# A change to a kernel

A Trainium2 kernel in raw Bass. Each change is traced through the code before it is run; then its result is given, and at the end why.

## The inputs

From the reference program:

~~~python
D_MODEL = 1024
BATCH = 1
SEQ = 256
DEPTH = 2
GRID_W = 64
CTX_LEN = 256
RMS_EPS = 1e-6
N_MOD = 9
FFN_HIDDEN = 2816
GM_GROUPS = 4
GM_WIDTH = 512
GM_CHUNK = 128
DN_HEADS = 4
DN_HEAD_DIM = 128
DN_WIDTH = DN_HEADS * DN_HEAD_DIM
DN_CONV = 5
DN_CHUNK = 64
MLA_HEADS = 8
MLA_NOPE = 64
MLA_ROPE = 32
MLA_QK = MLA_NOPE + MLA_ROPE
MLA_V = 64
MLA_WIDTH = MLA_HEADS * MLA_V
MLA_Q_LORA = 384
MLA_KV_LORA = 256
Q_BLOCK = 128
ROPE_BASE = 10000.0
N_BRANCH = 3
IN_SPLITS = (2 * GM_WIDTH, 3 * DN_WIDTH, DN_WIDTH, 4 * DN_HEADS, MLA_Q_LORA, MLA_KV_LORA + MLA_ROPE, N_BRANCH * D_MODEL)
IN_WIDTH = sum(IN_SPLITS)
kernel_name = 'hybrid_gmlp_deltanet_mla_prefix_dit'
_drawn_inputs = setup_inputs
def setup_inputs(seed: int = 0) -> dict:
    key = jax.random.key(seed)
    keys = iter(jax.random.split(key, 48))
    f32 = jnp.float32
    L, D = DEPTH, D_MODEL
    def nrm(shape, scale):
        return jax.random.normal(next(keys), shape, f32) * scale
    def gain(shape):
        return 1.0 + 0.05 * jax.random.normal(next(keys), shape, f32)
    dt = jnp.exp(jax.random.uniform(next(keys), (L, 2, DN_HEADS), f32, math.log(1e-3), math.log(1e-1)))
    a_log = jnp.log(jax.random.uniform(next(keys), (L, 2, DN_HEADS), f32, 1.0, 16.0))
    return {
        'x': nrm((BATCH, SEQ, D), 1.0),
        'c': nrm((BATCH, D), 1.0),
        'ctx': nrm((BATCH, CTX_LEN, D), 1.0),
        'c_ctx': nrm((D,), 1.0),
        'ada_w': nrm((L, D, N_MOD * D), D ** -0.5),
        'ada_b': nrm((L, N_MOD * D), 0.02),
        'ffn1_norm': gain((L, D)),
        'ffn1_w_gu': nrm((L, D, 2 * FFN_HIDDEN), D ** -0.5),
        'ffn1_w_down': nrm((L, FFN_HIDDEN, D), FFN_HIDDEN ** -0.5),
        'mix_norm': gain((L, D)),
        'w_in': nrm((L, D, IN_WIDTH), D ** -0.5),
        'gm_ln': gain((L, GM_WIDTH)),
        'gm_ws': nrm((L, GM_GROUPS, GM_CHUNK, GM_CHUNK), GM_CHUNK ** -0.5),
        'gm_bs': 1.0 + nrm((L, GM_GROUPS, GM_CHUNK), 0.1),
        'dn_conv': nrm((L, DN_CONV, 3 * DN_WIDTH), DN_CONV ** -0.5),
        'dn_a_log': a_log,
        'dn_dt_bias': jnp.log(jnp.expm1(dt)),
        'dn_out_norm': gain((L, DN_HEAD_DIM)),
        'mla_q_norm': gain((L, MLA_Q_LORA)),
        'mla_w_uq': nrm((L, MLA_Q_LORA, MLA_HEADS * MLA_QK), MLA_Q_LORA ** -0.5),
        'mla_kv_norm': gain((L, MLA_KV_LORA)),
        'mla_w_ukv': nrm((L, MLA_KV_LORA, MLA_HEADS * (MLA_NOPE + MLA_V)), MLA_KV_LORA ** -0.5),
        'mla_qk_norm_q': gain((L, MLA_QK)),
        'mla_qk_norm_k': gain((L, MLA_QK)),
        'w_branch_gm': nrm((L, GM_WIDTH, D), GM_WIDTH ** -0.5),
        'w_branch_dn': nrm((L, DN_WIDTH, D), DN_WIDTH ** -0.5),
        'w_branch_mla': nrm((L, MLA_WIDTH, D), MLA_WIDTH ** -0.5),
        'w_out': nrm((L, D, D), D ** -0.5),
        'ffn2_norm': gain((L, D)),
        'ffn2_w_gu': nrm((L, D, 2 * FFN_HIDDEN), D ** -0.5),
        'ffn2_w_down': nrm((L, FFN_HIDDEN, D), FFN_HIDDEN ** -0.5),
    }
def setup_inputs(seed=0):
    import zlib
    import numpy as np
    out = dict(_drawn_inputs(seed))
    spreads = {}
    factors = {'gm_ln': 3.185,
     'dn_out_norm': 3.54,
     'mla_q_norm': 8.0,
     'mla_kv_norm': 7.604,
     'mla_qk_norm_q': 8.0,
     'mla_qk_norm_k': 8.0}
    for name, (base, spread) in spreads.items():
        noise = np.random.default_rng([zlib.crc32(name.encode()), seed]).standard_normal(out[name].shape)
        drawn = base * np.exp(spread * noise) if base else spread * noise
        out[name] = jnp.asarray(drawn.astype(out[name].dtype))
    for name, factor in factors.items():
        out[name] = (out[name] * factor).astype(out[name].dtype)
    return out
~~~

## The kernel

This version passes the check below. Parts that the changes do not touch are left out, as marked.

~~~python
from contextlib import ExitStack
import numpy as np
import concourse.bass as bass
from concourse import mybir
F32 = mybir.dt.float32
F32R = mybir.dt.float32r
ACT = mybir.ActivationFunctionType
ALU = mybir.AluOpType
AX = mybir.AxisListType
P = 128
D = 1024
DC = D // P
SEQ = 256
CTX = 256
T = SEQ + CTX
DEPTH = 2
FFN = 2816
FC = FFN // P
EPS = 1e-6
GMW = 512
GMC = GMW // P
HEADS = 4
MH = 8
NOPE = 64
ROPE = 32
QK = NOPE + ROPE
LQ = 384
LKV = 256
GRID_W = 64
LEVELS = 7
UNIT = 256
PANEL = 8 * UNIT
RING = 3
HALF = PANEL // 2
HALVES = 3
ADA_PANELS = 36
ADA_FIRST = 8
ADA_PAIR = 2
PAR = {}
# ... lines 40 to 45 left out
NPAR = _at
CST = {}
# ... lines 48 to 52 left out
NCST = _at
def constants():
    c = np.zeros((P, NCST), np.float32)
    def put(name, a, rows=slice(0, P)):
        at, n = CST[name]
        c[rows, at:at + n] = a.reshape(a.shape[0], n)
# ... lines 59 to 93 left out
    def rows(w, cols):
        w = w[:, cols]
        return w.reshape(w.shape[0] // P, P, w.shape[1]).transpose(1, 0, 2)
    def half(a):
        if pending:
            out.append(np.concatenate([pending.pop(), a.reshape(P, -1)], axis=1))
        else:
            pending.append(a.reshape(P, -1))
    def put(*parts):
        assert not pending
        panel = np.zeros((P, PANEL), np.float32)
        at = 0
        for part in parts:
            flat = part.reshape(P, -1)
            panel[:, at:at + flat.shape[1]] = flat
            at += flat.shape[1]
        out.append(panel)
    def chunk(w, c0):
        a = rows(w, slice(c0, c0 + P))
        full = np.zeros((P, 8, P), np.float32)
        full[:, :a.shape[1], :a.shape[2]] = a
        half(full)
    def std(w, c0):
        chunk(w, c0)
        chunk(w, c0 + P)
    def ada_half(l, n):
        p, part = divmod(n, 2)
        half(rows(inp["ada_w"][l][part * 512:(part + 1) * 512], slice(p * UNIT, (p + 1) * UNIT)))
    def ada(l, p):
        ada_half(l, 2 * p)
        ada_half(l, 2 * p + 1)
# ... lines 125 to 194 left out
    def feat(v):
        return v.reshape(-1, P).T
    for l in range(DEPTH):
        def put(name, a, rows=slice(0, P)):
            at, n = PAR[name]
            out[rows, l, at:at + n] = a.reshape(a.shape[0], n)
# ... lines 201 to 212 left out
def modulation_params(inp):
    both = [np.concatenate([inp["ada_b"][l], inp["ffn1_norm"][l], inp["mix_norm"][l], inp["ffn2_norm"][l]])
            for l in range(DEPTH)]
    return np.stack(both).reshape(DEPTH, 96, P).transpose(2, 0, 1)
def panel_kinds():
    out, start = ["split"] * ADA_FIRST, {}
    def ffn(l, f, carry):
        start[l, "gu", f] = len(out)
        out.extend(["split"] * (FC // 2 * (2 + ADA_PAIR * carry)))
        start[l, "down", f] = len(out)
        out.extend(["split"] * (12 + 6 * carry))
# ... lines 224 to 237 left out
KINDS, START = panel_kinds()
N_PANELS = len(KINDS)
def product_owners():
    number, owner = {}, []
    def add(key, who):
        number[key] = len(owner)
        owner.append(who)
# ... lines 245 to 292 left out
def backbone(nc, wts, par_d, cst_d, mod_d, x_d, c_d, out_d, dbg=None):
    number, owner, counts = product_owners()
    split_before = np.cumsum([0] + [k != "raw" for k in KINDS]).tolist()
    with ExitStack() as ctx:
        def sb(name, shape, dt=F32):
            return ctx.enter_context(nc.sbuf_tensor(name, shape, dt))
        def sem(name):
            return ctx.enter_context(nc.semaphore(name))
# ... lines 301 to 317 left out
        SLOT = T * 4
        ARENA = 48 * SLOT
        base = -(-nc.sbuf_base // 32) * 32
        sb("arena", [P, 48 * T])
        def at(name, slot, n, dt=F32):
            return nc.alloc_sbuf_tensor_at(name, [P, n, T], dt, offset=base + slot * SLOT)
# ... lines 324 to 330 left out
        def view(at, n, w=T):
            return work[:, at * T:at * T + n * w].rearrange("p (n w) -> p n w", w=w)
# ... lines 333 to 348 left out
        S = view(16, 2)
        E = view(18, 2)
        EG = view(20, 2)
        att = view(22, 2)
        mt = view(24, 2)
        ml = view(26, 2)
        X = view(28, 2)
        XT = view(30, 2)
        Y = view(32, 2)
        gB = view(34, 2)
        vnew, nwT, kd, kg = mt, X, Y, gB
        vT = view(32, 2)
        acc = view(30, 2)
        CONV = 16 * T
# ... lines 363 to 385 left out
        bank = [ctx.enter_context(nc.psum_tensor(f"bank{i}", [P, 512], F32)) for i in range(8)]
        def C(name, rows=slice(0, P)):
            at, n = CST[name]
            return cst[rows, at:at + n]
        def par_of(name, a=0, b=None, rows=slice(0, P)):
            at, n = PAR[name]
            return par[rows, at + a:at + (n if b is None else b)]
        ident, ones = C("ident"), C("ones")
        tail = slice(NOPE, QK)
        def heads(ap):
            return ap.rearrange("p (h c) -> p h c", h=HEADS)
        cond_in = sem("cond_in")
        inputs_in = sem("inputs_in")
# ... lines 399 to 443 left out
        att_pt = sem("att_pt")
        att_o = sem("att_o")
        att_y = sem("att_y")
        conv_done = sem("conv_done")
        conv_silu = sem("conv_silu")
        tok_t = sem("tok_t")
        tok_c = sem("tok_c")
        dt_ready = sem("dt_ready")
        dt_ln = sem("dt_ln")
        g_ready = sem("g_ready")
        dpe = [sem(f"delta_product{d}") for d in range(2)]
        dact = [sem(f"delta_act{d}") for d in range(2)]
        ddve = [sem(f"delta_dve{d}") for d in range(2)]
        dpool = [sem(f"delta_pool{d}") for d in range(2)]
        decays_spread = [sem(f"decays_spread{d}") for d in range(2)]
        m_ready = sem("m_ready")
        yb_ready = sem("yb_ready")
        eps_ready = sem("eps_ready")
        act_step = sem("act_step")
        dve_step = sem("dve_step")
        pool_step = sem("pool_step")
        out_done = sem("out_done")
        ATT = [0, 4 * MH]
        S_BANKS = (0, 1, 4, 5)
        class Steps:
            def __init__(self, eng, s):
                self.eng, self.s, self.n = eng, s, 0
            def __call__(self, ins):
                ins.then_inc(self.s, 1)
                self.n += 1
                return self.n
            def wait(self, n=None):
                self.eng.wait_ge(self.s, self.n if n is None else n)
        def unit_plan():
            plan, n, m = {}, 0, 0
            def add(key, k):
                nonlocal n, m
                plan[key] = (n, m, k)
                n += 1
                m += k
# ... lines 484 to 498 left out
        def width(l):
            return T if l + 1 < DEPTH else SEQ
        def halves(nt):
            return [(0, slice(0, SEQ)), (1, slice(SEQ, T))][:nt // SEQ]
        def count_after(q, who):
            return counts[who][q + 1]
        def wait_drained(eng, key):
            q = number[key] if isinstance(key, tuple) else key
            eng.wait_ge(drained[owner[q]], count_after(q, owner[q]))
        def wait_product(eng, key):
            eng.wait_ge(prod, number[key] + 1)
        def bank_of(key):
            return bank[number[key] % 4]
        ORDER = [[2, 3, 0, 1], [3, 2, 1, 0]]
        D_PE, D_ACT, D_DVE, D_POOL = 18, 11, 16, 6
        block = ctx.enter_context(nc.Block())
        def half_source(slot, part):
            at = slot * PANEL + part * HALF
            return ring[:, at:at + HALF]
        class Splits:
            def __init__(self, one):
                self.one, self.n, self.r, self.per = one, 0, 0, 0
            def next(self, count=1):
                for _ in range(count):
                    while self.n < N_PANELS and KINDS[self.n] == "raw":
                        self.n += 1
                    if self.n >= N_PANELS:
                        return
                    self.one(self.n, split_before[self.n], self.r, self.per)
                    self.n += 1
            def past(self, start, half):
                self.upto(START[start] + half // 2 + 2)
            def upto(self, n):
                while self.n < min(n, N_PANELS):
                    if KINDS[self.n] == "raw":
                        self.n += 1
                    else:
                        self.next()
# ... lines 537 to 559 left out
            sp.wait_ge(out_done, 16 * DC)
        @block.gpsimd
        def _(pool):
            pool.memset(eps, EPS).then_inc(eps_ready, 1)
            pool.wait_ge(inputs_in, 16 * (DC + 2))
            for l in range(DEPTH):
                pool.wait_ge(att_y, ATT[l] + width(l) // P * MH)
                for a in (0, 258):
                    last = pool.memset(convin[:, :, :, a:a + 2], 0.0)
                last.then_inc(pads, 1)
                for j in range(4):
                    it = l * 4 + j
                    for n in range(1, LEVELS):
                        for d in range(2):
                            if n == 1:
                                pool.wait_ge(ddve[d], it * D_DVE + 4)
                            elif n == 2:
                                pool.wait_ge(ddve[d], it * D_DVE + 5)
                            else:
                                pool.wait_ge(dpe[d], it * D_PE + 2 + 2 * (n - 2))
                            dst = (ml if n % 2 == 0 else E)[:, d, :]
                            mask = C("level")[:, n * P:(n + 1) * P].unsqueeze(1).to_broadcast([P, HEADS, P])
                            pool.tensor_tensor(heads(dst), heads(mt[:, d, :]), mask, ALU.mult).then_inc(dpool[d], 1)
        @block.scalar
        def _(act):
            step = Steps(act, act_step)
            def round_panel(n, sb, r, per):
                for part in range(2):
                    b = 2 * sb + part
                    if part == 0:
                        act.wait_ge(panel_in[n % RING], 16 * (n // RING + 1) + r * (16 * per // RING))
                    if b >= HALVES:
                        act.wait_ge(half_used, b - HALVES + 1 + r * (2 * per))
                    act.activation(w_hi[:, b % HALVES, :], half_source(n % RING, part), ACT.Copy).then_inc(hi_ready, 1)
            splits = Splits(round_panel)
            def ada_copy(l, p, r=0, per=0):
                g = ADA_PANELS * l + p
                act.wait_ge(ada_product, g + 1 + r * per)
                if g:
                    act.wait_ge(ada_done, g + r * per)
                act.activation(ada_rows[:, :], bank[6][0:4, 0:UNIT], ACT.Copy).then_inc(ada_copied, 1)
            def square(key, k, src, rows=slice(0, P), w=T, buf=sq):
                n, m, _ = units[key]
                m += k
                if m >= 4:
                    act.wait_ge(summed, m - 3)
                act.activation(buf[rows, m % 4, 0:w], src, ACT.Square).then_inc(squares, 1)
            def root(key, size, w=T, rows=slice(0, P)):
                n, m, k = units[key]
                act.wait_ge(summed, m + k)
                if n >= 2:
                    act.wait_ge(scaled, n - 1)
                act.activation(rt[rows, n % 2, 0:w], bank[4 + n % 2][rows, 0:w], ACT.Sqrt, bias=eps[rows, :],
                               scale=1.0 / size).then_inc(roots, 1)
# ... lines 614 to 630 left out
            def ffn(l, f, w, carry):
# ... lines 632 to 636 left out
                def pair(i, loop=None):
                    r = 0 if loop is None else loop
                    more = r * body
                    def rounded(c):
                        act.wait_ge(drained["v"], v0 + 2 * i + c + 1 + 2 * more)
                        dst = flat[:, bass.ds(more * (2 * T) + (2 * i + c) * T, w)] if loop is not None else h_hi[:, 2 * i + c, 0:w]
                        act.activation(dst, sg[:, c, 0:w], ACT.Copy).then_inc(hidden_rounded, 1)
                    def gate(c):
                        act.wait_ge(prod, q0 + 1 + 4 * i + c + 4 * more)
                        if i:
                            act.wait_ge(hidden_ready, h0 + 2 * i + c - 1 + 2 * more)
                        act.activation(sg[:, c, 0:w], bank[(q0 + c) % 4][:, 0:w], ACT.Silu).then_inc(drained["a"], 1)
# ... lines 649 to 700 left out
            for l in range(DEPTH):
# ... lines 702 to 768 left out
                for i in range(nt * MH + 2):
                    if i < nt * MH:
# ... lines 771 to 774 left out
                        if a >= 4:
                            act.wait_ge(att_t, a - 3)
                        act.activation(pr[:, s, keys], bank[S_BANKS[s]][:, keys], ACT.Exp,
                                       scale=QK ** -0.5, bias=nb[:, s:s + 1],
                                       accum_out=rs[:, s:s + 1]).then_inc(att_exp, 1)
# ... lines 780 to 788 left out
                act.wait_ge(par_in, 16 * (l + 1))
                act.activation(t1, t1, ACT.Exp, scale=-1.0)
                act.activation(beta, gab[:, :, 8:16], ACT.Exp, scale=-1.0)
                step(act.activation(expa, par_of("a_log"), ACT.Exp))
                step.wait()
                act.activation(t1, t1, ACT.Ln, bias=ones[:, 0:1]).then_inc(dt_ln, 1)
                def conv_in(c):
                    key = (l, "qkv", c)
                    if c % 2 == 0:
                        splits.upto(START[l, "qkv"] + c // 2 + 2)
                    wait_product(act, key)
                    if 12 * l + c >= 3:
                        act.wait_ge(conv_done, 12 * l + c - 2)
                    act.activation(convin[:, c % 3, :, 2:258],
                                   bank_of(key)[:, :].rearrange("p (s w) -> p s w", s=2),
                                   ACT.Copy).then_inc(drained["a"], 1)
                def conv_out(c):
                    act.wait_ge(conv_done, 12 * l + c + 1)
                    dst = qT[:, c, :] if c < 4 else kT[:, c - 4, :] if c < 8 else vT[:, c % 2, :]
                    if c >= 10:
                        act.wait_ge(tok_t, 8 * l + c - 9)
                    act.activation(dst, acc[:, c % 2, :], ACT.Silu).then_inc(conv_silu, 1)
                def tok_copy(i):
                    act.wait_ge(tok_t, 8 * l + i + 1)
                    dst = (vtok if i < 4 else ktok)[:, :, (i % 4) * P:(i % 4 + 1) * P]
                    act.activation(dst, bank[6][:, :].rearrange("p (t c) -> p t c", t=4),
                                   ACT.Copy).then_inc(tok_c, 1)
                conv_in(0)
# ... lines 817 to 828 left out
                    if i > 0:
                        root((l, "qk", i - 1), 1.0)
                    if 2 <= i <= 5:
                        tok_copy(2 + i)
                    if i >= 5:
                        c = i - 5
                        if c == 1:
                            splits.upto(START[l, "z"] + 2)
                        elif c == 3:
                            splits.upto(START[l, "z"] + 3)
                        wait_product(act, (l, "z", c))
                        act.activation(sq[:, c, 0:w], bank_of((l, "z", c))[:, 0:w], ACT.Silu).then_inc(drained["a"], 1)
                for j in range(4):
                    it = l * 4 + j
                    for d in range(2):
                        A = bank[3 * d]
                        act.wait_ge(ddve[d], it * D_DVE + 1)
                        act.activation(E[:, d, :], E[:, d, :], ACT.Exp).then_inc(dact[d], 1)
                        act.activation(EG[:, d, :], A[:, :], ACT.Exp).then_inc(dact[d], 1)
                        act.wait_ge(ddve[d], it * D_DVE + 2)
                        act.activation(egam[:, d, :], gamc[:, d, :], ACT.Exp)
                        act.activation(kds[:, d, :], kds[:, d, :], ACT.Exp).then_inc(dact[d], 1)
                    for n in range(LEVELS):
                        for d in range(2):
                            act.wait_ge(dpe[d], it * D_PE + (3 if n == 0 else 2 + 2 * n))
                            act.activation((X if n == 0 else Y)[:, d, :], bank[3 * d][:, :],
                                           ACT.Copy).then_inc(dact[d], 1)
                    for d in range(2):
                        act.wait_ge(dpe[d], it * D_PE + 16)
                        act.activation(nwT[:, d, :], bank[3 * d][:, :], ACT.Copy, scale=-1.0).then_inc(dact[d], 1)
                for d in range(2):
                    act.wait_ge(ddve[d], (l * 4 + 4) * D_DVE)
                for i in range(4):
                    square((l, "o", i), 0, yb[:, i, 0:w], w=w, buf=o_sq)
                for i in range(4):
# ... lines 864 to 890 left out
        def _(pe):
            class Weights:
                def __init__(self):
                    self.n, self.part, self.r, self.per = 0, 0, 0, 0
                    self.release, self.left, self.following = None, None, None
                    self.unreported, self.owed, self.count = 0, 0, 0
                def raw(self):
                    n = self.n
                    assert KINDS[n] == "raw"
                    pe.wait_ge(panel_in[n % RING], 16 * (n // RING + 1))
                    self.n += 1
                    self.left, self.release = self.release, None
                    self.following = n % RING
                    self.owed = 0
                    return ring[:, n % RING * PANEL:(n % RING + 1) * PANEL]
# ... lines 906 to 922 left out
                def both(self):
                    assert self.part == 0
                    first = self.half()
                    left, owed = self.left, self.owed
                    second = self.half()
                    self.left, self.owed, self.unreported = left, owed, 2
                    return first, second
                def used(self, ins):
                    self.count += 1
                    if self.left is not None:
                        ins.then_inc(panel_left[self.left], 1)
                        self.left = None
                    elif self.owed and self.count > 1:
                        ins.then_inc(half_used, 1)
                        self.owed -= 1
                    if self.following is not None:
                        self.release, self.following = self.following, None
                    return ins
            weights = Weights()
            def free_bank(key):
                q = number[key]
                if q >= 4:
                    wait_drained(pe, q - 4)
            def product(out, parts, signal):
                for n, (lhsT, rhs) in enumerate(parts):
                    last = weights.used(pe.matmul(out, lhsT, rhs, start=n == 0, stop=n == len(parts) - 1))
                if signal is not None:
                    last.then_inc(signal, 1)
            def split_matmul(out, lhs, rhs, start, stop):
                for n, (a, b) in enumerate(((0, 0), (1, 0), (0, 1))):
                    last = weights.used(pe.matmul(out, lhs[a], rhs[b], start=start and n == 0, stop=stop and n == 2))
                return last
            def ada_turn(l, p, r=0, per=0):
                pe.wait_ge(ada_copied, ADA_PANELS * l + p + 1 + r * per)
                for c in range(2):
                    at = 2 * (2 * p + c)
                    out = bank[7][:, at:at + 2] if isinstance(r, int) else bank[7][:, bass.ds(r * (4 * per) + at, 2)]
                    last = pe.matmul(out, ada_rows[:, c * P:(c + 1) * P], C("fold", slice(0, 4)), start=True,
                                     stop=True)
                last.then_inc(ada_done, 1)
# ... lines 963 to 976 left out
            def sums(key, w=T, buf=sq):
                n, m, count = units[key]
                if n >= 2:
                    pe.wait_ge(roots, n - 1)
                for k in range(count):
                    pe.wait_ge(squares, m + k + 1)
                    pe.matmul(bank[4 + n % 2][:, 0:w], ones, buf[:, (m + k) % 4, 0:w],
                              start=k == 0, stop=k == count - 1).then_inc(summed, 1)
            def std(keys, w, src, ready, base):
                for c, key in enumerate(keys):
                    w2 = weights.half()
                    free_bank(key)
                    for k in range(DC):
                        if ready is not None:
                            pe.wait_ge(ready, base + k + 1)
                        last = split_matmul(bank_of(key)[:, 0:w], [x[:, k, :] for x in w2],
                                            [x[:, k, 0:w] for x in src], k == 0, k == DC - 1)
                    ready = None
                    last.then_inc(prod, 1)
            def head_sum(key, hd, w=T):
                n, m, count = units[key]
                if hd == 0:
                    pe.wait_ge(roots, n - 1)
                pe.wait_ge(squares, m + hd + 1)
                pe.matmul(bank[4 + n % 2][0:32, 0:w], C("pick", slice(0, QK))[:, 31 - hd:63 - hd],
                          sq[0:QK, (m + hd) % 4, 0:w], start=hd == 0, stop=hd == count - 1).then_inc(summed, 1)
            def streamed(outs, w, src, ready, base):
                for c, w2 in enumerate(weights.both()):
                    outs[c] = (outs[c], w2)
                for k in range(DC):
                    pe.wait_ge(ready, base + k + 1)
                    for out, w2 in outs:
                        last = split_matmul(out, [x[:, k, :] for x in w2], [x[:, k, 0:w] for x in src], k == 0,
                                            k == DC - 1)
                        if k == DC - 1:
                            last.then_inc(prod, 1)
# ... lines 1013 to 1096 left out
            for l in range(DEPTH):
# ... lines 1098 to 1157 left out
                def rotate_q(hd):
                    wait_drained(pe, (l, "q_spread", hd))
                    if hd or l:
                        pe.wait_ge(q_ready, MH * l + hd)
                    pe.matmul(bank[6][tail, 0:SEQ], C("rot", tail), qq[tail, hd, 0:SEQ], start=True,
                              stop=True).then_inc(q_rot, 1)
                pe.wait_ge(krw_ready, l + 1)
                pe.wait_ge(scaled, units[(l, "cq")][0] + 1)
                def spread(kind, w):
                    n = units[(l, kind)][0]
                    pe.wait_ge(inverted, 2 * l + 1 + (kind == "q"))
                    for hd in range(MH):
                        key = (l, kind + "_spread", hd)
                        free_bank(key)
                        pe.matmul(bank_of(key)[:, 0:w], ident[0:MH, hd:hd + 1].to_broadcast([MH, P]),
                                  rt[0:MH, n % 2, 0:w], start=True, stop=True).then_inc(prod, 1)
                        if kind == "q" and hd:
                            rotate_q(hd - 1)
# ... lines 1176 to 1189 left out
                for i in range(na + 3):
# ... lines 1191 to 1198 left out
                    if 1 < i <= na + 1:
# ... lines 1200 to 1204 left out
                        for n in range(nk):
                            last = pe.transpose(bank[2 + a % 2][:, n * P:(n + 1) * P], pr[:, a % 4, n * P:(n + 1) * P],
                                                ident)
                        last.then_inc(att_t, 1)
                    if i > 2:
# ... lines 1210 to 1222 left out
                def turn(i, src):
                    if 8 * l + i:
                        pe.wait_ge(tok_c, 8 * l + i)
                    for t in range(4):
                        last = pe.transpose(bank[6][:, t * P:(t + 1) * P], src[:, t * P:(t + 1) * P], ident)
                    last.then_inc(tok_t, 1)
                for p in range(6):
# ... lines 1230 to 1244 left out
                for j in range(4):
                    it = l * 4 + j
                    tiles = [ORDER[d][j] for d in range(2)]
                    def each(what, d):
                        for hd in range(HEADS):
                            last = what(hd, slice(hd * P, (hd + 1) * P), slice(tiles[d] * P, (tiles[d] + 1) * P))
                        last.then_inc(dpe[d], 1)
                    def mm(out, lhsT, rhs, start=True, stop=True):
                        return pe.matmul(out, lhsT, rhs, start=start, stop=stop)
                    for d in range(2):
                        pe.wait_ge(decays_spread[d], it + 1)
                        if it:
                            pe.wait_ge(ddve[d], it * D_DVE - 1)
                        mm(bank[6][:, 4 * d:4 * d + 4], C("upto" if d == 0 else "from"),
                           g[:, tiles[d], 4 * d:4 * d + 4])
                    for d in range(2):
                        A, upto = bank[3 * d], C("upto" if d == 0 else "from")
                        each(lambda hd, c, t: mm(A[:, c], gB[:, d, c], upto), d)
                    for d in range(2):
                        B, K = bank[3 * d + 1], bank[3 * d + 2]
                        if it:
                            pe.wait_ge(ddve[d], it * D_DVE)
                        def pairs(hd, c, t):
                            mm(B[:, c], kT[:, hd, t], kT[:, hd, t])
                            return mm(K[:, c], kT[:, hd, t], qT[:, hd, t])
                        each(pairs, d)
                    for d in range(2):
                        pe.wait_ge(ddve[d], it * D_DVE + 5)
                        pe.wait_ge(dact[d], it * D_ACT + 2)
                        each(lambda hd, c, t: pe.transpose(bank[3 * d][:, c], XT[:, d, c], ident), d)
                    for n in range(1, LEVELS):
                        level = E if n % 2 else ml
                        for d in range(2):
                            pe.wait_ge(dpool[d], it * D_POOL + n)
                            if n == 1:
                                pe.wait_ge(dact[d], it * D_ACT + 4)
                            else:
                                pe.wait_ge(ddve[d], it * D_DVE + 6 + n)
                            each(lambda hd, c, t: mm(bank[3 * d][:, c], level[:, d, c], X[:, d, c]), d)
                        for d in range(2):
                            pe.wait_ge(dact[d], it * D_ACT + 4 + n)
                            def step_z(hd, c, t):
                                if n < LEVELS - 1:
                                    mm(bank[3 * d + 1][:, c], XT[:, d, c], Y[:, d, c])
                                return mm(bank[3 * d + 2][:, c], Y[:, d, c], XT[:, d, c])
                            each(step_z, d)
                    for d in range(2):
                        pe.wait_ge(ddve[d], it * D_DVE + 13)
                        each(lambda hd, c, t: mm(bank[3 * d][:, c], kg[:, d, c], XT[:, d, c]), d)
                    for d in range(2):
                        pe.wait_ge(dact[d], it * D_ACT + 11)
                        def fresh(hd, c, t):
                            last = mm(bank[3 * d + 1][:, c], XT[:, d, c], vtok[:, tiles[d], c], stop=j == 0)
                            if j:
                                last = mm(bank[3 * d + 1][:, c], nwT[:, d, c], S[:, d, c], start=False)
                            return last
                        each(fresh, d)
                    for d in range(2):
                        pe.wait_ge(ddve[d], it * D_DVE + 14)
                        def outs(hd, c, t):
                            last = None
                            if tiles[d] < nt:
                                if j:
                                    mm(bank[3 * d][:, c], S[:, d, c], EG[:, d, c], stop=False)
                                last = mm(bank[3 * d][:, c], vnew[:, d, c], att[:, d, c], start=j == 0)
                            if j < 3:
                                last = mm(bank[3 * d + 2][:, c], kd[:, d, c], vnew[:, d, c])
                            return last
                        each(outs, d)
                for d in range(2):
                    pe.wait_ge(ddve[d], (l * 4 + 4) * D_DVE)
                for c in range(2):
                    sums((l, "o", c), w, o_sq)
# ... lines 1318 to 1350 left out
        def _(dve):
            step = Steps(dve, dve_step)
            tt, ts, stt = dve.tensor_tensor, dve.tensor_scalar, dve.scalar_tensor_tensor
            def rest_of_panel(n, sb, r, per):
                for part in range(2):
                    b = 2 * sb + part
                    dve.wait_ge(hi_ready, b + 1 + r * (2 * per))
                    tt(w_lo[:, b % HALVES, :], half_source(n % RING, part),
                       w_hi[:, b % HALVES, :].bitcast(F32), ALU.subtract).then_inc(
                           panel_left[n % RING] if part else lo_first, 1)
            splits = Splits(rest_of_panel)
            def reciprocal_root(key, w=T, rows=slice(0, P)):
                n = units[key][0]
                r = rt[rows, n % 2, 0:w]
                dve.wait_ge(roots, n + 1)
                step(dve.reciprocal(r, r))
                step.wait()
                return r
# ... lines 1369 to 1382 left out
            def norm(l, i, w):
                n = units[(l, "norm", i)][0]
                r = reciprocal_root((l, "norm", i), w)
                def rest(k):
                    dve.wait_ge(u_rounded, (3 * l + i) * DC + k + 1)
                    for s, cols in halves(w):
                        last = stt(u_lo[:, k, cols], sq[:, k % 4, cols], mods[:, l, 3 * i * DC + k, s:s + 1],
                                   u_hi[:, k, cols].bitcast(F32), ALU.add, ALU.subtract)
                    last.then_inc(mod_done, 1)
                for k in range(DC + 1):
# ... lines 1393 to 1405 left out
            def modulations(l, part):
                a, b = ((0, 2 * DC), (2 * DC, 3 * DC), (3 * DC, 9 * DC))[part]
                dve.wait_ge(ada_done, ADA_PANELS * l + (ADA_FIRST, ADA_PANELS - 7, ADA_PANELS)[part])
                step(tt(mods[:, l, a:b, :], bank[7][:, 2 * a:2 * b].rearrange("p (c s) -> p c s", s=2),
                        mod_par[:, l, a:b].unsqueeze(2).to_broadcast([P, b - a, 2]), ALU.add))
                step.wait()
                for i in ((0,), (), (1, 2))[part]:
                    c = (3 * i + 1) * DC
                    step(stt(scales[:, l, i, :, :], mods[:, l, c:c + DC, :], 1.0,
                             mod_par[:, l, 72 + i * DC:72 + (i + 1) * DC].unsqueeze(2).to_broadcast([P, DC, 2]),
                             ALU.add, ALU.mult))
                if part:
# ... lines 1418 to 1421 left out
            def residual(key, l, i, j, w, norm_key):
                wait_product(dve, key)
                for s, cols in halves(w):
                    last = stt(h[:, j, cols], bank_of(key)[:, cols], mods[:, l, (3 * i + 2) * DC + j, s:s + 1],
                               h[:, j, cols], ALU.mult, ALU.add)
                last.then_inc(drained["v"], 1)
                if norm_key is not None and j < DC - 1:
                    wait_drained(dve, key)
                    square_sum(norm_key, j, units_width[norm_key])
            def ffn(l, f, w, carry):
# ... lines 1432 to 1437 left out
                def pair(i, loop=None):
                    r = 0 if loop is None else loop
                    more = r * body
                    def up(c):
                        dve.wait_ge(prod, q0 + 4 * i + 3 + c + 4 * more)
                        dve.wait_ge(drained["a"], a0 + 2 * i + c + 1 + 2 * more)
                        tt(sg[:, c, 0:w], sg[:, c, 0:w], bank[(q0 + 2 + c) % 4][:, 0:w],
                           ALU.mult).then_inc(drained["v"], 1)
                    def rest(c):
                        if loop is not None:
                            at = more * (2 * T) + (2 * i + c) * T
                            hi, lo = flat_hi[:, bass.ds(at, w)], flat_lo[:, bass.ds(at, w)]
                        else:
                            hi, lo = h_hi[:, 2 * i + c, 0:w], h_lo[:, 2 * i + c, 0:w]
                        dve.wait_ge(hidden_rounded, h0 + 2 * i + c + 1 + 2 * more)
                        tt(lo, sg[:, c, 0:w], hi.bitcast(F32), ALU.subtract).then_inc(hidden_ready, 1)
                    splits.next(2)
                    if carry is not None and i:
# ... lines 1456 to 1484 left out
                for j in range(DC):
# ... lines 1486 to 1488 left out
                    residual((l, "down", f, j), l, 0 if f == 0 else 2, j, w, following)
            def rope(dst, source, at, out_sem):
                tmp = rsin[tail, at, 0:SEQ]
                step(tt(tmp, source, C("sin", tail), ALU.mult))
                step(tt(dst, dst, C("cos", tail), ALU.mult))
                step.wait()
                return tt(dst, dst, tmp, ALU.add).then_inc(out_sem, 1)
            dve.wait_ge(cond_ready, 1)
            tt(c4[:, :, 2:4], cond[:, :, :], c4[:, :, 0:2].bitcast(F32), ALU.subtract).then_inc(c_ready, 1)
            for p in range(ADA_FIRST):
                splits.upto(p + 2)
# ... lines 1500 to 1504 left out
            for l in range(DEPTH):
# ... lines 1506 to 1538 left out
                dve.wait_ge(ab_read, l + 1)
                step(tt(gab[:, :, 0:8], gab[:, :, 0:8], par_of("dt_bias").unsqueeze(1).to_broadcast([P, 4, 8]), ALU.add))
                step.wait()
                step(ts(t1, gab[:, :, 0:8], -1.0, None, ALU.mult))
# ... lines 1543 to 1553 left out
                for c in range(GMC):
                    key = (l, "spatial", c)
                    wait_product(dve, key)
                    bias = par_of("gm_bs", c * P, (c + 1) * P).unsqueeze(1).to_broadcast([P, nt, P])
                    stt(gtmp[:, c % 2, 0:w].rearrange("p (t c) -> p t c", c=P),
                        bank_of(key)[:, 0:w].rearrange("p (t c) -> p t c", c=P),
# ... lines 1560 to 1617 left out
                step.wait()
                step(stt(g, g, -1.0, expa.unsqueeze(1).to_broadcast([P, 4, 8]), ALU.mult, ALU.mult))
                step(dve.reciprocal(beta, beta))
                step.wait()
# ... lines 1622 to 1652 left out
                def per_head(x):
                    return x.unsqueeze(2).to_broadcast([P, HEADS, P])
                for j in range(4):
                    it = l * 4 + j
                    tiles = [ORDER[d][j] for d in range(2)]
                    def spread_decays(j):
                        for d in range(2):
                            dve.tensor_copy(heads(gB[:, d, :]),
                                            per_head(g[:, ORDER[d][j], 4 * d:4 * d + 4])).then_inc(decays_spread[d], 1)
                    if j == 0:
                        spread_decays(0)
                    for d in range(2):
                        A = heads(bank[3 * d][:, :])
                        end = P - 1 if d == 0 else 0
                        dve.wait_ge(dpe[d], it * D_PE + 1)
                        step(dve.tensor_copy(gamc[:, d, :], bank[6][:, 4 * d:4 * d + 4]))
                        step.wait()
                        step(tt(heads(E[:, d, :]), A, per_head(gamc[:, d, :]), ALU.subtract))
                        step(tt(kds[:, d, :], A[:, :, end], gamc[:, d, :], ALU.subtract))
                        step.wait()
                        stt(heads(E[:, d, :]), heads(E[:, d, :]), 0.0,
                            C("not_upto" if d == 0 else "not_from").unsqueeze(1).to_broadcast([P, HEADS, P]),
                            ALU.min, ALU.add).then_inc(ddve[d], 1)
                        dve.wait_ge(ddve[d], it * D_DVE + 1)
                        dve.sem_inc(ddve[d], 1)
                    for d in range(2):
                        dve.wait_ge(dpe[d], it * D_PE + 2)
                        dve.wait_ge(dact[d], it * D_ACT + 1)
                        tt(att[:, d, :], bank[3 * d + 2][:, :], E[:, d, :], ALU.mult).then_inc(ddve[d], 1)
                        step(tt(mt[:, d, :], bank[3 * d + 1][:, :], E[:, d, :], ALU.mult))
                        step.wait()
                        tt(heads(mt[:, d, :]), heads(mt[:, d, :]), per_head(beta[:, tiles[d], 4 * d:4 * d + 4]),
                           ALU.mult).then_inc(ddve[d], 1)
                    for d in range(2):
                        dve.wait_ge(ddve[d], it * D_DVE + 4)
                        step(tt(heads(ml[:, d, :]), heads(mt[:, d, :]),
                                C("level")[:, 0:P].unsqueeze(1).to_broadcast([P, HEADS, P]), ALU.mult))
                        step.wait()
                        tt(heads(XT[:, d, :]), ident.unsqueeze(1).to_broadcast([P, HEADS, P]), heads(ml[:, d, :]),
                           ALU.subtract).then_inc(ddve[d], 1)
                    for d in range(2):
                        end = P - 1 if d == 0 else 0
                        qs = qT[:, :, tiles[d] * P:(tiles[d] + 1) * P]
                        dve.wait_ge(dact[d], it * D_ACT + 3)
                        step(dve.tensor_copy(eL[:, d, :], heads(EG[:, d, :])[:, :, end]))
                        step.wait()
                        tt(heads(EG[:, d, :]), heads(EG[:, d, :]), qs, ALU.mult).then_inc(ddve[d], 1)
                        tt(heads(kg[:, d, :]), heads(ktok[:, tiles[d], :]), per_head(egam[:, d, :]),
                           ALU.mult).then_inc(ddve[d], 1)
                    for n in range(1, LEVELS):
                        for d in range(2):
                            dve.wait_ge(dpe[d], it * D_PE + 3 + 2 * n)
                            if n < LEVELS - 1:
                                step(tt(X[:, d, :], X[:, d, :], bank[3 * d + 1][:, :], ALU.subtract))
                            tt(XT[:, d, :], XT[:, d, :], bank[3 * d + 2][:, :], ALU.subtract).then_inc(ddve[d], 1)
                    for d in range(2):
                        step(tt(heads(kd[:, d, :]), heads(ktok[:, tiles[d], :]), per_head(kds[:, d, :]), ALU.mult))
                        dve.wait_ge(dpe[d], it * D_PE + 17)
                        tt(heads(vnew[:, d, :]), heads(bank[3 * d + 1][:, :]),
                           per_head(beta[:, tiles[d], 4 * d:4 * d + 4]), ALU.mult).then_inc(ddve[d], 1)
                    if j < 3:
                        spread_decays(j + 1)
                    for d in range(2):
                        dve.wait_ge(dpe[d], it * D_PE + 18)
                        t = tiles[d]
                        if t < nt:
                            out = yb[:, :, t * P:(t + 1) * P]
                            o = heads(bank[3 * d][:, :])
                            if j % 2 == 0:
                                dve.tensor_copy(out, o).then_inc(ddve[d], 1)
# ... lines 1723 to 1726 left out
                    for d in range(2):
                        if j == 3:
                            dve.wait_ge(ddve[d], (it + 1) * D_DVE - 1)
                            dve.sem_inc(ddve[d], 1)
                        elif j:
                            step(tt(heads(S[:, d, :]), heads(S[:, d, :]), per_head(eL[:, d, :]), ALU.mult))
                            step.wait()
                            tt(S[:, d, :], S[:, d, :], bank[3 * d + 2][:, :], ALU.add).then_inc(ddve[d], 1)
                        else:
                            dve.tensor_copy(S[:, d, :], bank[3 * d + 2][:, :]).then_inc(ddve[d], 1)
                    for d in range(2):
                        dve.wait_ge(ddve[d], (it + 1) * D_DVE)
                for i in range(4):
                    if i == 2:
# ... lines 1741 to 1747 left out
                for pair in range(DC // 2):
                    more = l + 1 < DEPTH
                    splits.upto(START[l, "merge", pair] + (5 if more else 3))
                    for b in range(3):
                        for c in range(2):
# ... lines 1753 to 1755 left out
                            m = macc[:, c, 0:w]
                            dst = m if b == 0 else mtmp[:, c, 0:w]
                            tt(dst, sig[:, 2 * b + c, 0:w], bank_of(key)[:, 0:w], ALU.mult).then_inc(drained["v"], 1)
                            if b:
                                wait_drained(dve, key)
# ... lines 1761 to 1768 left out
                    for c in range(2):
                        j = 2 * pair + c
                        dve.wait_ge(m_rounded, DC * l + j + 1)
                        tt(m_lo[:, j, 0:w], macc[:, c, 0:w], m_hi[:, j, 0:w].bitcast(F32),
                           ALU.subtract).then_inc(m_ready, 1)
                if l + 1 < DEPTH:
                    modulations(l + 1, 0)
# ... lines 1776 to 1783 left out
_NAMES = ("wts", "par", "cst", "mod", "x", "c")
def kernel(**inputs):
# ... lines 1786 to 1797 left out
    args = [nc.dram_tensor("in_" + n, arrays[n].shape, F32, kind="ExternalInput").ap() for n in _NAMES]
    args.append(nc.dram_tensor("out", (D, SEQ), F32, kind="ExternalOutput").ap())
# ... lines 1800 to 1803 left out
~~~

## The check

Each version is built for the chip and then run in the instruction-level simulator with its race detector on. The run must end, and the outputs must be finite and agree with the reference within bounds. A version can fail by a data race, a semaphore race, a deadlock, NaN or inf, wrong values, a read of memory that it has not written, or a refusal by the build. The simulator fills memory that was never written with NaN and refuses most reads of bytes that still belong to an earlier tile.

## Change 1, to the kernel above

~~~diff
--- before.py
+++ after.py
@@ -572,12 +572,12 @@
                     for n in range(1, LEVELS):
                         for d in range(2):
                             if n == 1:
-                                pool.wait_ge(ddve[d], it * D_DVE + 4)
+                                pool.wait_ge(ddve[d], it * D_DVE + 3)
                             elif n == 2:
                                 pool.wait_ge(ddve[d], it * D_DVE + 5)
                             else:
                                 pool.wait_ge(dpe[d], it * D_PE + 2 + 2 * (n - 2))
-                            dst = (ml if n % 2 == 0 else E)[:, d, :]
+                            dst = (ml if n % 2 else E)[:, d, :]
                             mask = C("level")[:, n * P:(n + 1) * P].unsqueeze(1).to_broadcast([P, HEADS, P])
                             pool.tensor_tensor(heads(dst), heads(mt[:, d, :]), mask, ALU.mult).then_inc(dpool[d], 1)
         @block.scalar
@@ -841,11 +841,10 @@
                 for j in range(4):
                     it = l * 4 + j
                     for d in range(2):
-                        A = bank[3 * d]
-                        act.wait_ge(ddve[d], it * D_DVE + 1)
+                        act.wait_ge(ddve[d], it * D_DVE + 2)
                         act.activation(E[:, d, :], E[:, d, :], ACT.Exp).then_inc(dact[d], 1)
-                        act.activation(EG[:, d, :], A[:, :], ACT.Exp).then_inc(dact[d], 1)
-                        act.wait_ge(ddve[d], it * D_DVE + 2)
+                        act.activation(EG[:, d, :], bank[3 * d][:, :], ACT.Exp).then_inc(dact[d], 1)
+                    for d in range(2):
                         act.activation(egam[:, d, :], gamc[:, d, :], ACT.Exp)
                         act.activation(kds[:, d, :], kds[:, d, :], ACT.Exp).then_inc(dact[d], 1)
                     for n in range(LEVELS):
@@ -1269,11 +1268,11 @@
                             return mm(K[:, c], kT[:, hd, t], qT[:, hd, t])
                         each(pairs, d)
                     for d in range(2):
-                        pe.wait_ge(ddve[d], it * D_DVE + 5)
+                        pe.wait_ge(ddve[d], it * D_DVE + 4)
                         pe.wait_ge(dact[d], it * D_ACT + 2)
                         each(lambda hd, c, t: pe.transpose(bank[3 * d][:, c], XT[:, d, c], ident), d)
                     for n in range(1, LEVELS):
-                        level = E if n % 2 else ml
+                        level = ml if n % 2 else E
                         for d in range(2):
                             pe.wait_ge(dpool[d], it * D_POOL + n)
                             if n == 1:
@@ -1678,18 +1677,18 @@
                     for d in range(2):
                         dve.wait_ge(dpe[d], it * D_PE + 2)
                         dve.wait_ge(dact[d], it * D_ACT + 1)
-                        tt(att[:, d, :], bank[3 * d + 2][:, :], E[:, d, :], ALU.mult).then_inc(ddve[d], 1)
                         step(tt(mt[:, d, :], bank[3 * d + 1][:, :], E[:, d, :], ALU.mult))
                         step.wait()
                         tt(heads(mt[:, d, :]), heads(mt[:, d, :]), per_head(beta[:, tiles[d], 4 * d:4 * d + 4]),
                            ALU.mult).then_inc(ddve[d], 1)
-                    for d in range(2):
-                        dve.wait_ge(ddve[d], it * D_DVE + 4)
-                        step(tt(heads(ml[:, d, :]), heads(mt[:, d, :]),
+                        dve.wait_ge(ddve[d], it * D_DVE + 3)
+                        step(tt(heads(XT[:, d, :]), heads(mt[:, d, :]),
                                 C("level")[:, 0:P].unsqueeze(1).to_broadcast([P, HEADS, P]), ALU.mult))
                         step.wait()
-                        tt(heads(XT[:, d, :]), ident.unsqueeze(1).to_broadcast([P, HEADS, P]), heads(ml[:, d, :]),
+                        tt(heads(XT[:, d, :]), ident.unsqueeze(1).to_broadcast([P, HEADS, P]), heads(XT[:, d, :]),
                            ALU.subtract).then_inc(ddve[d], 1)
+                    for d in range(2):
+                        tt(att[:, d, :], bank[3 * d + 2][:, :], E[:, d, :], ALU.mult).then_inc(ddve[d], 1)
                     for d in range(2):
                         end = P - 1 if d == 0 else 0
                         qs = qT[:, :, tiles[d] * P:(tiles[d] + 1) * P]
~~~

### Trace

1. The hunks, in order.
 - Pool: the n=1 wait goes from `ddve` +4 to +3. The destination flips, so odd n writes `ml` and even n writes `E`.
 - ACT: the wait becomes +2 before `E`/`EG`. `egam`/`kds` move to a second loop without a wait.
 - PE transposes: the `ddve` wait goes from +5 to +4.
 - PE levels: `level` flips to match Pool.
 - DVE: the `att` product (reads bank 3d+2 and `E`) moves behind both directions' `mt` and `XT`. The level-0 product goes into `XT` instead of `ml`, and the second loop over d is merged into the first.

2. Counts on `ddve[d]` per iteration.
 - New order: `E` stt 1, `sem_inc` 2, `mt` 3, `XT` 4, `att` 5, `EG` 6, `kg` 7, six `XT` updates 8..13, `vnew` 14, output 15, state 16. D_DVE = 16 still holds.
 - Old order: `att` 3, `mt` 4, `XT` 5. Each consumer must be rechecked against the new meaning.
 - All increments come from the DVE, and `sem_inc` follows `dve.wait_ge(ddve[d], it * D_DVE + 1)`. No second engine can therefore fill these counts.

3. Pool, n=1 (first trip, it=0).
 - It waits for `ddve` 3, which is `mt` times `beta` complete, so its input is ready.
 - It writes `ml`. The previous reader of `ml` is the PE at n=5 of the prior iteration. The DVE waited for `dpe` +18 of that iteration before starting this one, so the read is over.
 - At it=0 the arena slots 26-27 may have had other tenants in omitted lines. Before count 3 the DVE has waited for `dpe` 2 and `dact` 1, so earlier PE and ACT work lies behind the write.

4. Pool, n=2 to 6.
 - n=2 writes `E` after `ddve` 5. Count 5 is now `att`, the last DVE reader of `E`; the `mt` product read it earlier behind `step.wait()`.
 - n=3 writes `ml` after `dpe` +4, the first product of n=1, which read `ml`.
 - n=4 writes `E` after +6, the n=2 product that read `E`.
 - n=6 writes `E` after +10, the n=4 product.
 - The parities agree with `level = ml if n % 2 else E`.

5. ACT.
 - Does dropping the separate wait expose `gamc` or `kds`? The first loop waits for `ddve[d]` +2 for both d. That count follows the stt, which follows `step.wait()` over the `kds` write, and `gamc` was waited on earlier still.
 - Bank 3d: the DVE reads it for `E` and `kds` before that same `step.wait()`. The `EG` exponential therefore does not meet a DVE read of the bank.
 - `dact` stays 1 `E`, 2 `EG`, 3 `kds`, 4 X copy, 5..10 Y copies, 11 `nwT`. The `egam` activation still immediately precedes `kds` of the same d on ACT's strict FIFO.

6. DVE, `XT`.
 - `XT` receives `mt` times level 0, `step.wait()` follows, then `ident - XT` in place with identical patterns. All operands are in SBUF, so they are legal.
 - `acc` shares slots 30-31 with `XT`. ACT's last `acc` reads are the `conv_out` Silus, before its first `E` exponential in program order, and the DVE has waited for `dact` +1. That read is over.
 - The previous iteration's PE reads of `XT` precede `dpe` +18, already awaited.

7. PE transposes. With `ddve` 4, `XT` is complete. With `dact` 2, ACT has finished reading bank 3d. The write to bank 3d is ordered.

8. What else did the old +5 wait give the PE? It stood above count 3 (`att`) and 4 (`mt`), so it also said that the DVE had finished reading banks 3d+1 and 3d+2. The new +4 covers `mt` (bank 3d+1) but not `att`, now count 5:
 `tt(att[:, d, :], bank[3 * d + 2][:, :], E[:, d, :], ALU.mult).then_inc(ddve[d], 1)`.
 The next PE write of that bank is `step_z` at n=1: `return mm(bank[3 * d + 2][:, c], Y[:, d, c], XT[:, d, c])`. Is it ordered behind the read by another wait?

9. Every PE wait from the transposes to that write, at it=0, d=0:
 - `ddve[0]` 4 and `ddve[1]` 4: both come before either `att` in the DVE's program.
 - `dpool[0]` 1 and `dpool[1]` 1: Pool's n=1 needs only `ddve` 3 on each d. Pool's n=2, which does need 5, increments to 2 and is not awaited until the PE's n=2.
 - `dact[d]` 4: the X copy, which waits for `dpe` 3, the transpose.
 - `dact[d]` 5: the Y copy, which waits for `dpe` 4, the first n=1 product. ACT's only earlier DVE wait here is +2.
 None leads back to `att`. The `ddve` wait of `6 + n` exists only in the `else` for n≥2 (value 8), after `step_z` of n=1 was issued.

10. Does the DVE itself hold the PE back? Its n=1 update waits for `dpe` +5, the result of `step_z`, which is the opposite direction. Nothing requires `att` to be finished first. The same holds for d=1 with bank 5, and for every iteration.

11. Could timing cover it? The DVE issues `att` for d=0 and d=1 directly after `XT` for d=1. The PE must still do d=1 transposes, ACT a copy, the PE a product and ACT another copy. The read is likely over in practice, but that is duration and not an edge. The Trainium skill's PSUM page states that a TensorE write and a VectorE access to one bank and quadrant must be guarded by a semaphore, and that the hardware does not arbitrate. Were the read late, `att` would take values from the n=1 product.

12. Remaining places.
 - Bank 3d+1 at n=1: the `mt` read is count 3, below 4, so it is ordered.
 - `vnew`, sharing `mt`: written after `dpe` 17, behind the PE's wait for `dpool` 6, so Pool's last `mt` read is done.
 - `outs` waits for 14, above `att` at 5.
 - No wait cycle appears: Pool's n=2 needs `att`, which needs only `dpe` 2 and `dact` 1.

13. Weighing. Counts, buffer swaps and the ACT regrouping hold. One pair stays unordered on every schedule: the DVE's read of bank 3d+2 for `att` and the PE's n=1 `step_z` write to it. The values would probably come out right by timing, so a race report is the expected first failure, in the first delta iteration. The remaining chance of passing is that the detector only sees overlap in time.

Verdict before the run: it fails with a data race (chance of passing: 9 in 100).

### Result

The version failed with a data race.

~~~text
PsumBankConflict: PSUM bank conflict (core 0): PE WRITE(bank2) and the earlier DVE READ(bank2) both use PSUM bank 2, partitions 0-31, and nothing orders them: the earlier instruction is DVE instruction #678 and engine PE is only synchronized with DVE instructions through #677.
Prior Instruction I-16900 : DVE TensorTensor out=[dt.float32@work_52_set+11264:[[18432, 128], [1, 512]]] in=[dt.float32@bank2_set:[[512, 128], [1, 512]], dt.float32@work_52_set+9216:[[18432, 128], [1, 512]]] op=AluOpType.mult  update:S[delta_dve0]++1
Current Instruction I-6873 :  PE Matmult out=[dt.float32@bank2_set:[[512, 128], [1, 128]]] in=[dt.float32@work_52_set+15360:[[18432, 128], [1, 128]], dt.float32@work_52_set+16384:[[18432, 128], [1, 128]]] start_tensor_calc=True stop_tensor_calc=True tile_size=(128, 128) tile_position=(0, 0) 
~~~

## Trying a fix

Steps 8 and 9 found this: DVE instruction #678 reads `bank2` into `att` for d=0, updating `delta_dve0`, while PE's `step_z` product writes `bank2`, synchronized only through DVE #677. PE needs count 5 before n=1 `step_z`; waiting there leaves the transposes at count 4.

~~~diff
--- before.py
+++ after.py
@@ -1283,4 +1283,6 @@
                         for d in range(2):
                             pe.wait_ge(dact[d], it * D_ACT + 4 + n)
+                            if n == 1:
+                                pe.wait_ge(ddve[d], it * D_DVE + 5)
                             def step_z(hd, c, t):
                                 if n < LEVELS - 1:
~~~

Count 5 is `att`, so the wait orders both reads, of banks 2 and 5, before the n=1 writes. Later products follow in PE order. No cycle arises: `att` needs only `dpe` 2 and `dact` 1, both reached earlier. No count changes. The remaining risk is a second fault in the swapped `ml`/`E` buffers or an earlier tenant of slots 26-27 in left-out lines; the DVE wrote `ml` there before, so this is small. Chance of passing: 91 in 100.

The patched version passed the check.

The pass confirms that the added wait orders what the checker named; the patched version was not run on a chip. The patch cures the fault, and the change is otherwise kept. It gives up the n=1 `step_z` running ahead of `att`, including its bank 3d+1 product, which does not need that wait. Restoring +5 at the transposes would also order the pair, but would take back that hunk. No run tested the other hunks alone.

## Why change 1 failed

Before the change, the transpose wait of +5 on `ddve[d]` stood above `att` at count 3, so it ordered both PSUM reads ahead of every later PE write. The rule comes from the PSUM page: a TensorE write and a VectorE read of one bank and quadrant need an order. If the two overlapped, a chip would raise `PSUM_COLLISION` and mostly return wrong data; that overlap is not run.

The trace in hindsight. The forecast before the first run was right. Steps 8 and 9 decided it, and the patched version passed with that one pair ordered.

The counts recompute as given. One word fails: step 9's "Every PE wait from the transposes to that write" leaves out `pe.wait_ge(dact[d], it * D_ACT + 2)`. Step 7 has it, and it needs only `ddve` 2, so the finding stands.

Step 6's "ACT's last `acc` reads are the `conv_out` Silus, before its first `E` exponential" rests partly on left-out lines, where `conv_out` is called. Step 13's doubt, that the detector "only sees overlap in time", is settled: the message complains that "nothing orders them".

To carry over. When a change moves a PSUM read later on one engine and lowers another engine's wait on the same counter, recount what the old wait also covered, and trace every wait ahead of the next write to each bank that was read.
